# A change to a kernel

A Trainium2 kernel in raw Bass. Each change is traced through the code before it is run; then its result is given, and at the end why.

## The inputs

From the reference program:

~~~python
D_MODEL = 1024
BATCH = 1
SEQ = 1024
DEPTH = 2
HEAD_DIM = 64
N_HEADS_A = D_MODEL // (2 * HEAD_DIM)
N_HEADS_B = D_MODEL // (2 * HEAD_DIM)
WIDTH_A = N_HEADS_A * HEAD_DIM
WIDTH_B = N_HEADS_B * HEAD_DIM
MIX_WIDTH = WIDTH_A + WIDTH_B
IN_COLS_A = 4 * WIDTH_A
IN_COLS = IN_COLS_A + 3 * WIDTH_B
D_DECAY_LORA = 64
D_AAA_LORA = 64
D_GATE_LORA = 128
DILATED_PAIRS = ((128, 1), (512, 4), (2048, 16))
ROPE_THETA = 10000.0
N_FOURIER_GROUPS = 8
FOURIER_GROUP = D_MODEL // N_FOURIER_GROUPS
D_FF = ((8 * D_MODEL // 3 + 127) // 128) * 128
N_EVEN = (DEPTH + 1) // 2
N_ODD = DEPTH // 2
RMS_EPS = 1e-6
LNX_EPS = 64e-5
L2_EPS = 1e-12
NEG_BIG = -1e30
F32 = jnp.float32
kernel_name = 'hybrid_rwkv7_dilated_fnet_block'
_drawn_inputs = setup_inputs
def setup_inputs(seed: int = 0) -> dict:
    key = jax.random.key(seed)
    ks = jax.random.split(key, 26)
    nrm = lambda k, shape, s: jax.random.normal(k, shape, F32) * s
    ident3 = lambda k, C, n: jnp.broadcast_to(jnp.array([0.0, 1.0, 0.0], F32)[None, :, None], (n, 3, C)) + nrm(k, (n, 3, C), 0.2)
    return {
        'x': nrm(ks[0], (BATCH, SEQ, D_MODEL), 1.0),
        'c': nrm(ks[1], (BATCH, D_MODEL), 1.0),
        'ada_w': nrm(ks[2], (DEPTH, D_MODEL, 6 * D_MODEL), D_MODEL ** -0.5),
        'ada_b': nrm(ks[3], (DEPTH, 6 * D_MODEL), 0.02),
        'norm_g': 1.0 + nrm(ks[4], (DEPTH, 4, D_MODEL), 0.05),
        'mix_in': nrm(ks[5], (N_EVEN, D_MODEL, IN_COLS), D_MODEL ** -0.5),
        'mix_conv': ident3(ks[6], IN_COLS_A, N_EVEN),
        'rwkv_w0': jax.random.uniform(ks[7], (N_EVEN, 2, WIDTH_A), F32, -6.0, -1.0),
        'rwkv_w1': nrm(ks[8], (N_EVEN, 2, WIDTH_A, D_DECAY_LORA), WIDTH_A ** -0.5),
        'rwkv_w2': nrm(ks[9], (N_EVEN, 2, D_DECAY_LORA, WIDTH_A), 0.1 * D_DECAY_LORA ** -0.5),
        'rwkv_a0': nrm(ks[10], (N_EVEN, 2, WIDTH_A), 0.5),
        'rwkv_a1': nrm(ks[11], (N_EVEN, 2, WIDTH_A, D_AAA_LORA), WIDTH_A ** -0.5),
        'rwkv_a2': nrm(ks[12], (N_EVEN, 2, D_AAA_LORA, WIDTH_A), 0.5 * D_AAA_LORA ** -0.5),
        'rwkv_g1': nrm(ks[13], (N_EVEN, WIDTH_A, D_GATE_LORA), WIDTH_A ** -0.5),
        'rwkv_g2': nrm(ks[14], (N_EVEN, D_GATE_LORA, WIDTH_A), D_GATE_LORA ** -0.5),
        'rwkv_k_k': 0.85 + nrm(ks[15], (N_EVEN, WIDTH_A), 0.1),
        'rwkv_k_a': 1.0 + nrm(ks[16], (N_EVEN, WIDTH_A), 0.1),
        'rwkv_r_k': nrm(ks[17], (N_EVEN, N_HEADS_A, HEAD_DIM), 0.1),
        'rwkv_lnx_w': 1.0 + nrm(ks[18], (N_EVEN, WIDTH_A), 0.05),
        'rwkv_lnx_b': nrm(ks[19], (N_EVEN, WIDTH_A), 0.02),
        'mix_out': nrm(ks[20], (N_EVEN, MIX_WIDTH, D_MODEL), MIX_WIDTH ** -0.5),
        'fnet_w': nrm(ks[21], (N_ODD, D_MODEL, D_MODEL), D_MODEL ** -0.5),
        'ffn_up': nrm(ks[22], (DEPTH, D_MODEL, 2 * D_FF), D_MODEL ** -0.5),
        'ffn_conv': ident3(ks[23], 2 * D_FF, DEPTH),
        'ffn_down': nrm(ks[24], (DEPTH, D_FF, D_MODEL), D_FF ** -0.5),
    }
def setup_inputs(seed=0):
    import zlib
    import numpy as np
    out = dict(_drawn_inputs(seed))
    spreads = {}
    factors = {'rwkv_w1': 8.0, 'rwkv_w2': 8.0, 'rwkv_lnx_w': 5.297, 'rwkv_lnx_b': 29.067}
    for name, (base, spread) in spreads.items():
        noise = np.random.default_rng([zlib.crc32(name.encode()), seed]).standard_normal(out[name].shape)
        drawn = base * np.exp(spread * noise) if base else spread * noise
        out[name] = __import__('jax').numpy.asarray(drawn.astype(out[name].dtype))
    for name, factor in factors.items():
        out[name] = (out[name] * factor).astype(out[name].dtype)
    return out
~~~

## The kernel

This version passes the check below. Parts that the changes do not touch are left out, as marked.

~~~python
from contextlib import ExitStack
import math
import numpy as np
import concourse.bass as bass
from concourse import mybir
F32 = mybir.dt.float32
F32R = mybir.dt.float32r
U32 = mybir.dt.uint32
ALU = mybir.AluOpType
ACT = mybir.ActivationFunctionType
AX = mybir.AxisListType
P = 128
D = 1024
S = 1024
KT = D // P
TT = S // P
HALF = 512
HD = 64
NH = 8
WA = NH * HD
DFF = ((8 * D // 3 + 127) // 128) * 128
FT = DFF // P
# ... lines 23 to 35 left out
    def sb(self, name, shape, dt=F32):
        return self.ctx.enter_context(self.nc.sbuf_tensor(f"{self.name}_{name}", shape, dt))
    def ps(self, name, shape, dt=F32):
        return self.ctx.enter_context(self.nc.psum_tensor(f"{self.name}_{name}", shape, dt))
    def sem(self, name):
        self.sems.append(self.nc.alloc_semaphore(f"{self.name}_{name}"))
        return self.sems[-1]
# ... lines 43 to 50 left out
        self.eng, self.sem, self.n, self.base = eng, sem, 0, 0
# ... lines 52 to 125 left out
        self.nc, self.slots = nc, slots
# ... lines 127 to 142 left out
        ins = self.nc.vector.scalar_tensor_tensor(self.acc[:, slot, :], self.w[:, slot, k, :], self.silu[:, k:k + 1],
                                                  self.acc[:, slot, :] if k else self.bpad[:, slot, :], ALU.mult, ALU.add)
# ... lines 145 to 154 left out
def norm_to_features(nc, name, x_src, norm_row, mod_row, at, consts, h_hi, h_lo):
    ident = consts["ident"]
    with ExitStack() as ctx:
# ... lines 158 to 196 left out
        def _(pool):
# ... lines 198 to 201 left out
            for n, (half, f) in enumerate(steps):
# ... lines 203 to 206 left out
                span = slice(half * HALF, (half + 1) * HALF)
# ... lines 208 to 210 left out
        def _(dve):
            def low_part(n):
                half, f = steps[n]
                span = slice(half * HALF, (half + 1) * HALF)
# ... lines 215 to 246 left out
def split_products(nc, out, a_hi, a_lo, b_hi, b_lo, first, last):
    nc.tensor.matmul(out, a_hi, b_hi, start=first, stop=False)
    nc.tensor.matmul(out, a_hi, b_lo, start=False, stop=False)
    return nc.tensor.matmul(out, a_lo, b_hi, start=False, stop=last)
def project_qkv(nc, mix_in, h_hi, h_lo, consts, rope_cos, rope_sin, qk_d, v_d, ada_w, ada_b, mod_d):
# ... lines 252 to 254 left out
    with ExitStack() as ctx:
# ... lines 256 to 258 left out
        w_hi = s.sb("w_hi", [P, 2, KT, WA], F32R)
        w_lo = s.sb("w_lo", [P, 2, KT, WA], F32R)
# ... lines 261 to 464 left out
def project_convolved(nc, mix_in, conv_cols, h_hi, h_lo, z_d, ada_w, ada_b, mod_d, consts):
# ... lines 466 to 468 left out
    with ExitStack() as ctx:
        s = Scope(nc, ctx, "za")
        w_raw = s.sb("w_raw", [P, B, KT, P])
        w_hi = s.sb("w_hi", [P, 2, KT, P], F32R)
        w_lo = s.sb("w_lo", [P, 2, KT, P], F32R)
# ... lines 474 to 571 left out
        def _(pe):
# ... lines 573 to 578 left out
            with pe.Fori(0, M // B) as i:
                for j in range(B):
                    pe.wait_ge(lo_done, i * B + (j + 1))
                    pe.wait_ge(conv_done, i * B + (j + 1))
                    for half in range(2):
                        span = slice(half * HALF, (half + 1) * HALF)
# ... lines 585 to 768 left out
def lora_hidden(nc, z_d, w1, a1, g1, tw, ta, tg):
    KU = WA // P
    with ExitStack() as ctx:
# ... lines 772 to 775 left out
        u_loaded, w_loaded, mm_done, out_done = s.sem("u_loaded"), s.sem("w_loaded"), s.sem("mm_done"), s.sem("out_done")
# ... lines 777 to 785 left out
        def _(pe):
            pe.wait_ge(w_loaded, 80)
            pe.wait_ge(u_loaded, 16)
            for i in range(3):
                for half in range(2):
                    span = slice(half * HALF, (half + 1) * HALF)
# ... lines 792 to 805 left out
def prepare_recurrence(nc, z_d, w2, a2, g2, tab, consts, tw, ta, tg, lw_d, aa_d, kk_d, bon_d, gate_d, vr_d):
# ... lines 807 to 809 left out
    with ExitStack() as ctx:
# ... lines 811 to 869 left out
        def _(pe):
            mm = nc.tensor.matmul
            def product(n, lhs, rhs):
                for half in range(2):
                    span = slice(half * HALF, (half + 1) * HALF)
# ... lines 875 to 877 left out
            for f in range(KU):
# ... lines 879 to 889 left out
                for half in range(2):
                    span = slice(half * HALF, (half + 1) * HALF)
# ... lines 892 to 906 left out
        def _(act):
            A = nc.scalar.activation
            def key(f):
# ... lines 910 to 914 left out
                A(sq[:, f % 2, :], kk[:, f, :], ACT.Square).then_inc(sq_done, 1)
            def rate(f):
                act.wait_ge(asum, f + 1)
                act.wait_ge(rest_set, 1)
                A(both[:, f % 2, :], both[:, f % 2, :], ACT.Identity, scale=vec[:, K_A, f:f + 1], bias=rest[:, f:f + 1]).then_inc(rated, 1)
            for f in range(KU):
                key(f)
                for i, at in enumerate((W0, A0, W0 + 1, A0 + 1)):
# ... lines 923 to 927 left out
                    A(out[:, place(f, i), :], result(f * NA + i), ACT.Sigmoid, bias=vec[:, at, f:f + 1]).then_inc(act_read, 1)
# ... lines 929 to 932 left out
                A(gate[:, f % 2, :], result(f * NA + NA - 1), ACT.Copy).then_inc(act_read, 1)
                act.wait_ge(rv_loaded[f], 32)
                A(vr[:, f % 2, ::-1], v[:, f, :], ACT.Copy).then_inc(vr_done, 1)
# ... lines 936 to 939 left out
            A(root[:, :], ps_sq[:, :], ACT.Sqrt, bias=eps[:, 0:1]).then_inc(root_in, 1)
# ... lines 941 to 979 left out
def recurrence(nc, z_d, vr_d, lw_d, aa_d, kk_d, tab, consts, ff, ysum):
# ... lines 981 to 984 left out
    with ExitStack() as ctx:
# ... lines 986 to 1055 left out
        def _(sp):
# ... lines 1057 to 1059 left out
            for m in range(NPAIR):
                for g in range(2):
# ... lines 1062 to 1066 left out
                    span = tokens_of(g, m)
                    for dst, src in ((lw, lw_d[g]), (aa, aa_d[g]), (kx, z_d[KU:2 * KU]), (kk, kk_d), (rx, z_d[0:KU])):
                        sp.dma_start(dst[g][:, :, :], src[:, :, span].rearrange("f p t -> p f t")).then_inc(f_loaded[g], 16)
# ... lines 1070 to 1223 left out
        def _(act):
            A = nc.scalar.activation
            def tokens(g, m):
                for c in range(2):
                    act.wait_ge(turned[g], 4 * m + c + 1)
                    A(xn[g][:, :, c::2, 2 * CH:3 * CH], bank(g, c).rearrange("p (f h e) -> p h f e", f=KU, h=2), ACT.Copy).then_inc(tok_c[g], 1)
                act.wait_ge(turned[g], 4 * m + 3)
                A(units(rz[g][:, :, 0:CH]), bank(g, 2).rearrange("p (f h e) -> p h f e", f=KU, h=2), ACT.Copy).then_inc(tok_c[g], 1)
                act.wait_ge(turned[g], 4 * m + 4)
                for c in range(2):
                    src = bank(g, 3)[other(c), :].rearrange("p (f h e) -> p h f e", f=KU, h=2)
                    A(units(wv[g][other(c), c, :, :]), src, ACT.Copy).then_inc(tok_c[g], 1)
            def values(g, m):
                act.wait_ge(mv_done[g], m + 1)
                A(rz[g][:, :, CH:2 * CH], bank(g, 2).rearrange("p (u e) -> p u e", u=UN), ACT.Copy).then_inc(mv_c[g], 1)
            def level_u(g, m, i):
                b = LEVELS[i]
                act.wait_ge(u_done[g], NL * m + i + 1)
                if i == 0:
                    A(U[g][:, :, :], bank(g, 1).rearrange("p (u e) -> p u e", u=UN), ACT.Copy).then_inc(u_c[g], 1)
                else:
                    A(cols(U[g][:, :, :], b, 1), narrow(g, 1, b), ACT.Copy).then_inc(u_c[g], 1)
            def solved(g, m):
                act.wait_ge(z_done[g], m + 1)
                both_banks = pb[:, 4 * g + 2:4 * g + 4, :].rearrange("p h (f n) -> p h f n", f=KU)
                A(units(zt[g][:, :, :]), both_banks[:, :, :, 0:CH], ACT.Copy).then_inc(z_c[g], 1)
                for c in range(2):
                    A(units(wv[g][side(c), c, :, :]), both_banks[side(c), :, :, CH:2 * CH], ACT.Copy).then_inc(z_c[g], 1)
            def out(g, m, c):
                n = 2 * m + c
                act.wait_ge(step_done[g], n + 1)
                A(ysum[:, g, :, n * CH:(n + 1) * CH], bank(g, 2 * c + 1)[:, 0:KU * CH].rearrange("p (f t) -> p f t", f=KU), ACT.Copy).then_inc(y_c[g], 1)
# ... lines 1256 to 1263 left out
            def f_exps(g, m):
# ... lines 1265 to 1269 left out
                A(e1[g][:, :, :], cc[g][:, :, :], ACT.Exp, scale=DECAY).then_inc(f_exp[g], 1)
                act.wait_ge(f_before[g], m + 1)
                A(lw[g][:, :, :], lw[g][:, :, :], ACT.Exp, scale=DECAY).then_inc(f_exp[g], 1)
                A(cc[g][:, :, :], cc[g][:, :, :], ACT.Exp, scale=-DECAY).then_inc(f_exp[g], 1)
# ... lines 1274 to 1324 left out
        def _(dve):
# ... lines 1326 to 1384 left out
            def f_centre(g, m):
# ... lines 1386 to 1390 left out
                V.tensor_tensor(halves(cc[g][:, :, :]), halves(cc[g][:, :, :]), mids[g][:, :, :].unsqueeze(3).broadcast_to([P, KU, 2, CH]),
                                ALU.subtract).then_inc(f_centred[g], 1)
            def f_shift(g, m):
                dve.wait_ge(f_centred[g], m + 1)
                V.tensor_tensor(lw[g][:, :, :], cc[g][:, :, :], lw[g][:, :, :], ALU.subtract).then_inc(f_before[g], 1)
# ... lines 1396 to 1444 left out
def finish_recurrence(nc, tab, consts, ysum, bon_d, gate_d, ya_d):
    vec, heads = consts["vec"], consts["heads"]
    LNW, LNB = 7, 8
    with ExitStack() as ctx:
# ... lines 1449 to 1471 left out
        def _(dve):
# ... lines 1473 to 1481 left out
            for half in range(2):
                span = slice(half * HALF, (half + 1) * HALF)
                V.reciprocal(root[:, span], root[:, span]).then_inc(rstd_done, 1)
# ... lines 1485 to 1542 left out
def gather_mixed(nc, ya_d, yb_d, consts, y_hi, y_lo):
    ident = consts["ident"]
    KU = WA // P
    with ExitStack() as ctx:
# ... lines 1547 to 1551 left out
        a_loaded, b_loaded, turned, copied, hi_done, lo_done = (s.sem(n) for n in (
# ... lines 1553 to 1555 left out
        def _(sp):
            sp.dma_start(yb[:, :, :], yb_d.rearrange("(t p) n -> p t n", p=P)).then_inc(b_loaded, 16)
            sp.dma_start(ya[:, :, :], ya_d.rearrange("(t p) s -> p t s", p=P)).then_inc(a_loaded, 16)
# ... lines 1559 to 1575 left out
        def _(act):
            act.wait_ge(a_loaded, 16)
            for f in range(KU):
                nc.scalar.activation(y_hi[:, f, :], ya[:, f, :], ACT.Copy).then_inc(hi_done, 1)
            for f in range(KU):
                act.wait_ge(copied, 2 * f + 2)
                nc.scalar.activation(y_hi[:, KU + f, :], y32[:, f, :], ACT.Copy).then_inc(hi_done, 1)
        @block.gpsimd
        def _(pool):
            for f in range(2 * KU):
                pool.wait_ge(hi_done, f + 1)
                src = ya[:, f, :] if f < KU else y32[:, f - KU, :]
                nc.gpsimd.tensor_tensor(y_lo[:, f, :], src, y_hi[:, f, :].bitcast(F32), ALU.subtract).then_inc(lo_done, 1)
class Tail:
# ... lines 1590 to 1631 left out
        self.nc.scalar.activation(self.sq, y, ACT.Square, accum_out=self.ss[:, t:t + 1]).then_inc(self.ss_done, 1)
# ... lines 1633 to 1642 left out
    def scale_x(self, act, t):
# ... lines 1644 to 1646 left out
        self.nc.scalar.activation(self.xs[t % len(self.xs)], self.x[t % self.XS], ACT.Copy, scale=self.rstd2[:, t:t + 1]).then_inc(self.xs_done, 1)
    def high_part(self, act, t):
        act.wait_ge(self.h32_done, t + 1)
        self.nc.scalar.activation(self.h_hi[:, :, t * P:(t + 1) * P], self.h32[t % len(self.h32)], ACT.Copy).then_inc(self.hi_done, 1)
# ... lines 1651 to 1684 left out
    def low_part(self, pool, t):
        pool.wait_ge(self.hi_done, t + 1)
        span = slice(t * P, (t + 1) * P)
        self.nc.gpsimd.tensor_tensor(self.h_lo[:, :, span], self.h32[t % len(self.h32)], self.h_hi[:, :, span].bitcast(F32), ALU.subtract).then_inc(self.lo_done, 1)
# ... lines 1689 to 1702 left out
def project_residual(nc, name, w_rows, x_src, x_dst, gate_row, norm_row, columns, consts, h_hi, h_lo, f):
    w_v = w_rows.rearrange("(t p) n -> t p n", p=P)
    with ExitStack() as ctx:
        s = Scope(nc, ctx, name)
        w_raw = s.sb("w_raw", [P, 3, D])
        w_hi = s.sb("w_hi", [P, KT, D], F32R)
        w_lo = s.sb("w_lo", [P, KT, D], F32R)
# ... lines 1710 to 1736 left out
        def _(act):
            for k in range(KT):
                act.wait_ge(raw_loaded[k % 3], 16 * (k // 3 + 1))
                nc.scalar.activation(w_hi[:, k, :], w_raw[:, k % 3, :], ACT.Copy).then_inc(hi_done, 1)
# ... lines 1741 to 1749 left out
        def _(pool):
            tail.set_eps()
            for k in range(KT):
                pool.wait_ge(hi_done, k + 1)
                nc.gpsimd.tensor_tensor(w_lo[:, k, :], w_raw[:, k % 3, :], w_hi[:, k, :].bitcast(F32), ALU.subtract).then_inc(lo_done, 1)
# ... lines 1755 to 1773 left out
        def _(pe):
            for t in range(TT):
                if t >= 2:
                    pe.wait_ge(tail.y_scaled, t - 1)
                for half in range(2):
                    span = slice(half * HALF, (half + 1) * HALF)
                    for k in range(KT):
                        if t == 0 and half == 0:
                            pe.wait_ge(lo_done, k + 1)
                        ins = split_products(nc, ps[:, t % 2, span], h_hi[:, k, t * P:(t + 1) * P], h_lo[:, k, t * P:(t + 1) * P],
                                             w_hi[:, k, span], w_lo[:, k, span], k == 0, k == KT - 1)
                ins.then_inc(mm_done, 1)
                if t:
                    tail.turn(pe, t - 1)
# ... lines 1788 to 1800 stand in the diff
    with ExitStack() as ctx:
        s = Scope(nc, ctx, name)
        u_raw = s.sb("u_raw", [P, 2, 2, KT, P])
        u_s = s.sb("u_s", [P, HK, P])
# ... lines 1805 to 1824 stand in the diff
        tail = Tail(nc, s, consts, gate_row, norm_row, x_src, x_dst, columns, None, None, dict(
            gate=rows[:, 0, :], norm=rows[:, 1, :], sq=rows[:, 2, :], sq2=rows[:, 3, :], x=[h["x"][:, j, :] for j in range(4)],
            xs=[y[:, t, :] for t in range(TT)], h32=[y[:, t, :].rearrange("p (f c) -> p f c", c=P) for t in range(TT)], ps=[turned]), False)
        block = s.block()
        def side(g):
            return ps[(PLAIN - 1 - g) % 2 if g < PLAIN else 0]
        def bank(g, x, half):
            return side(g)[:, 2 * x + half, :]
        def both(g, x):
            return flat(side(g)[:, 2 * x:2 * x + 2, :])
        in_m1, in_m6, in_m7 = (ps[1][:, j, :] for j in range(3))
        def raw(g, x, k):
            return u_raw[:, g % 2, x, k * HK:(k + 1) * HK, :]
        def quarter(part, k, half):
            return part[:, k * HK:(k + 1) * HK, half * HALF:(half + 1) * HALF]
        def of_f(k, half):
            return f[:, half * HK:(half + 1) * HK, k * HALF:(k + 1) * HALF]
# ... lines 1842 to 1848 left out
        def source(g, i):
            if g < PLAIN:
                return raw(g, (VAL, GATE, VAL, GATE)[i], i // 2)
            return (raw(g, GATE, 0), raw(g, GATE, 0), raw(g, VAL, 0), u_s[:, :, :], raw(g, VAL, 1), raw(g, GATE, 1), u_s[:, :, :])[i]
        def part_of(q):
            return GROUPS[q // FT], q % FT
        SPLITS = [q for q in range(NQ) if q < FT or q % FT not in KEPT]
        RINGED = [q for q in range(NQ) if q % FT not in KEPT]
        kept = [h_lo[:, j, :] for j in range(KT)] + [h_hi[:, j, :] for j in range(HK, KT)]
        def weights(q):
# ... lines 1859 to 1866 stand in the diff
            if q % FT == FT - 1:
                eng.wait_ge(tile_done, GROUPS[q // FT][-1] + 1)
            else:
                eng.wait_ge(k_done, q - q // FT + 1)
        @block.sync
        def _(sp):
            def load_up(g):
# ... lines 1874 to 1880 stand in the diff
            def load_part(q):
# ... lines 1882 to 1896 stand in the diff
                if g:
                    store_act(g - 1)
                if g + 2 < NG:
                    load_up(g + 2)
            if PLAIN < NG:
                sp.wait_ge(tlo_done, 4)
# ... lines 1903 to 1913 stand in the diff
                    tail.load_x(sp, (k - 9) // 3)
                if q == 20:
                    tail.load_rows(sp)
                    if follows:
# ... lines 1918 to 1926 stand in the diff
            tail.all_stored(sp)
        @block.scalar
        def _(act):
# ... lines 1930 to 1936 stand in the diff
                    act.wait_ge(s_done, 4 * (g - PLAIN) + (None, 3, 2, 1, None, None, 4)[i])
                A(u_hi[:, n % RING], source(g, i), ACT.Copy).then_inc(uhi_done, 1)
            def ahead(n):
                if n < ITEMS:
                    g = n // 4 if n < 4 * PLAIN else PLAIN + (n - 4 * PLAIN) // 7
                    split(g, n - first(g))
            def split_sum(i):
                act.wait_ge(t_done, (1, 3, 2, 4)[i])
                if i == 3:
                    act.wait_ge(umm_done, first(PLAIN) - 2)
                A(tokens(split_t(i, 0)), features(of_f(*T_AT[i])), ACT.Copy).then_inc(thi_done, 1)
            def middle(g, x):
                if g < PLAIN:
                    act.wait_ge(umm_done, first(g) + 4 - x)
                elif x == VAL:
                    act.wait_ge(c21_done, g - PLAIN + 1)
                else:
                    act.wait_ge(c12_done, g - PLAIN + 1)
                if g and x == VAL:
                    act.wait_ge(glu_done, g)
                if g and x == GATE:
                    act.wait_ge(act_stored, 16 * g)
                A(z[:, x, :], both(g, x), ACT.Copy, scale=conv_cols[:, 1, g + x * FT:g + x * FT + 1]).then_inc(mid_done, 1)
            def gelu(g):
# ... lines 1961 to 1975 stand in the diff
                n = first(g)
                if g < PLAIN:
                    for i in range(4):
                        ahead(n + i + RING)
                        if g and i == 0:
                            gelu(g - 1)
                        if PLAIN < NG and g == 0 and i >= 1:
                            split_sum((1, 0, 2)[i - 1])
                        if PLAIN < NG and g == PLAIN - 1 and i == 2:
                            split_sum(3)
                        if i == 2:
                            middle(g, VAL)
                        if g == NG - 1 and i in (1, 2):
                            split_part(i - 1)
                    middle(g, GATE)
                else:
                    act.wait_ge(umm_done, n + 1)
                    A(m1[:, :], in_m1, ACT.Copy).then_inc(m1_done, 1)
                    ahead(n + RING)
                    ahead(n + 1 + RING)
                    gelu(g - 1)
                    if g == NG - 1:
                        split_part(0)
                        split_part(1)
                    for i in range(2, 5):
                        ahead(n + i + RING)
                    middle(g, VAL)
                    for i in range(5, 7):
                        ahead(n + i + RING)
                    middle(g, GATE)
            split_part(2)
            gelu(NG - 1)
            for q in range(3, NQ):
                split_part(q)
                p, k = divmod(q, FT)
# ... lines 2011 to 2016 stand in the diff
                        if k == 6 + 5 * i and follows:
# ... lines 2018 to 2024 stand in the diff
            for i, t in enumerate(GROUPS[-1]):
                act.wait_ge(tile_done, t + 1)
                tail.square(act, t, slots[i])
            if follows:
                for t in GROUPS[-1]:
                    tail.square_x(act, t)
                    tail.scale_x(act, t)
                for t in GROUPS[-1]:
                    tail.features_above(act, t, KT // 2)
        @block.gpsimd
        def _(pool):
            G = nc.gpsimd
            tail.set_eps()
            def low(g, i):
                n = first(g) + i
                pool.wait_ge(uhi_done, n + 1)
                G.tensor_tensor(u_lo[:, n % RING], source(g, i), u_hi[:, n % RING].bitcast(F32), ALU.subtract).then_inc(ulo_done, 1)
            for g in range(NG):
                if g < PLAIN:
                    for i in range(4):
# ... lines 2045 to 2051 stand in the diff
                G.tensor_tensor(raw(g, VAL, 0), raw(g, GATE, 0), raw(g, VAL, 0), ALU.subtract).then_inc(s_done, 1)
                low(g, 0)
                pool.wait_ge(s_done, m + 2)
                pool.wait_ge(ulo_done, n + 1)
                G.tensor_tensor(raw(g, GATE, 0), u_s[:, :, :], raw(g, GATE, 0), ALU.subtract).then_inc(s_done, 1)
                pool.wait_ge(s_done, m + 3)
                for i in range(1, 5):
                    low(g, i)
                pool.wait_ge(ulo_done, n + 4)
                G.tensor_tensor(u_s[:, :, :], raw(g, GATE, 1), raw(g, GATE, 0), ALU.subtract).then_inc(s_done, 1)
# ... lines 2062 to 2065 left out
        def _(dve):
            V = nc.vector
            def sums_of_features():
                b11, b12, b21, b22 = of_f(0, 0), of_f(0, 1), of_f(1, 0), of_f(1, 1)
                V.tensor_tensor(b11, b12, b11, ALU.subtract).then_inc(t_done, 1)
                dve.wait_ge(t_done, 1)
                V.tensor_tensor(b12, b22, b12, ALU.subtract).then_inc(t_done, 1)
                dve.wait_ge(t_done, 2)
                V.tensor_tensor(b22, b22, b11, ALU.subtract).then_inc(t_done, 1)
                dve.wait_ge(t_done, 3)
                V.tensor_tensor(b21, b21, b22, ALU.subtract).then_inc(t_done, 1)
            def low_sum(i, count):
                dve.wait_ge(thi_done, count)
                V.tensor_tensor(tokens(split_t(i, 1)), features(of_f(*T_AT[i])), tokens(split_t(i, 0)).bitcast(F32),
                                ALU.subtract).then_inc(tlo_done, 1)
            def convolve(g, x):
                n = 2 * g + 1 - x
                dve.wait_ge(mid_done, n + 1)
                c = g + x * FT
# ... lines 2085 to 2087 left out
                V.scalar_tensor_tensor(z[:, x, 0:S - 1], both(g, x)[:, 1:S], conv_cols[:, 2, c:c + 1], z[:, x, 0:S - 1],
                                       ALU.mult, ALU.add).then_inc(conv_done, 1)
            def product(g):
                dve.wait_ge(conv_done, 2 * g + 2)
                dve.wait_ge(gelu_done, g + 1)
                V.tensor_tensor(z[:, GATE, :], z[:, GATE, :], z[:, VAL, :], ALU.mult).then_inc(glu_done, 1)
            def split_part(q):
                n = len(part_of(q)[0]) * P
                if q in SPLITS:
# ... lines 2097 to 2105 stand in the diff
                n, m = first(g), g - PLAIN
                if g < PLAIN:
                    if g:
                        product(g - 1)
                    if g == NG - 1:
                        split_part(0)
                        split_part(1)
                    if g == PLAIN - 1 and PLAIN < NG:
                        low_sum(3, 4)
                    convolve(g, VAL)
                    if g == 0 and PLAIN < NG:
                        low_sum(1, 1)
                    convolve(g, GATE)
                    if g == 0 and PLAIN < NG:
                        low_sum(0, 2)
                        low_sum(2, 3)
                else:
                    dve.wait_ge(umm_done, n + 2)
                    dve.wait_ge(m1_done, m + 1)
                    V.tensor_tensor(u2[:, :], in_m6, m1[:, :], ALU.add).then_inc(u2_done, 1)
                    dve.wait_ge(umm_done, n + 3)
                    dve.wait_ge(u2_done, 2 * m + 1)
                    V.tensor_tensor(u3[:, :], in_m7, u2[:, :], ALU.add).then_inc(u3_done, 1)
                    product(g - 1)
                    if g == NG - 1:
                        split_part(0)
                        split_part(1)
                    dve.wait_ge(umm_done, n + 4)
                    V.tensor_tensor(u2[:, :], bank(g, VAL, 1), u2[:, :], ALU.add).then_inc(u2_done, 1)
                    dve.wait_ge(u2_done, 2 * m + 2)
                    dve.wait_ge(u3_done, m + 1)
                    V.tensor_tensor(bank(g, VAL, 1), bank(g, VAL, 1), u3[:, :], ALU.add).then_inc(c22_done, 1)
                    dve.wait_ge(umm_done, n + 5)
                    V.tensor_tensor(bank(g, VAL, 0), bank(g, VAL, 0), u3[:, :], ALU.add).then_inc(c21_done, 1)
                    convolve(g, VAL)
                    dve.wait_ge(umm_done, n + 6)
                    V.tensor_tensor(bank(g, GATE, 0), bank(g, GATE, 0), m1[:, :], ALU.add).then_inc(c11_done, 1)
                    dve.wait_ge(umm_done, n + 7)
                    V.tensor_tensor(bank(g, GATE, 1), bank(g, GATE, 1), u2[:, :], ALU.add).then_inc(c12_done, 1)
                    convolve(g, GATE)
            split_part(2)
            product(NG - 1)
            for q in range(3, NQ):
                split_part(q)
                p, k = divmod(q, FT)
                if q == FT:
# ... lines 2152 to 2154 left out
                if p:
                    for i, t in enumerate(GROUPS[p - 1]):
# ... lines 2157 to 2164 left out
            for i, t in enumerate(GROUPS[-1]):
# ... lines 2166 to 2168 left out
            if follows:
                for t in GROUPS[-1]:
                    tail.invert_x(dve, t)
                for t in GROUPS[-1]:
                    tail.features(dve, t, KT // 2)
        @block.tensor
        def _(pe):
            def times(out, n, b_hi, b_lo, begin=True, end=True):
                for k in range(HK):
                    ins = split_products(nc, out, u_hi[:, n % RING, k, :], u_lo[:, n % RING, k, :], b_hi[:, k, :], b_lo[:, k, :],
                                         begin and k == 0, end and k == HK - 1)
# ... lines 2180 to 2184 left out
            def plain(g):
                for i in range(4):
                    n, x, k = first(g) + i, (VAL, GATE)[i % 2], i // 2
                    pe.wait_ge(ulo_done, n + 1)
# ... lines 2189 to 2192 left out
                    ins.then_inc(umm_done, 1)
            def seven(g):
                n, m = first(g), g - PLAIN
                pe.wait_ge(ulo_done, n + 1)
                if m == 0:
                    pe.wait_ge(conv_done, 2 * (PLAIN - 1))
                else:
                    pe.wait_ge(m1_done, m)
                times(in_m1, n, *b(0, 0)).then_inc(umm_done, 1)
                pe.wait_ge(ulo_done, n + 2)
# ... lines 2203 to 2206 left out
                times(in_m6, n + 1, *of_t(1)).then_inc(umm_done, 1)
                pe.wait_ge(ulo_done, n + 3)
                if m:
                    pe.wait_ge(u3_done, m)
                times(in_m7, n + 2, *of_t(2)).then_inc(umm_done, 1)
                pe.wait_ge(ulo_done, n + 4)
                pe.wait_ge(conv_done, 2 * g - 1)
                times(bank(g, VAL, 1), n + 3, *of_t(0)).then_inc(umm_done, 1)
                pe.wait_ge(ulo_done, n + 5)
                times(bank(g, VAL, 0), n + 4, *of_t(3)).then_inc(umm_done, 1)
                pe.wait_ge(ulo_done, n + 6)
                pe.wait_ge(conv_done, 2 * g)
                times(bank(g, GATE, 0), n + 5, *b(1, 0)).then_inc(umm_done, 1)
                pe.wait_ge(ulo_done, n + 7)
                times(bank(g, GATE, 1), n + 6, *b(1, 1)).then_inc(umm_done, 1)
            def down(q):
                tiles, k = part_of(q)
                w_hi, w_lo = weights(q)
                pe.wait_ge(dlo_done, splits_to(q))
                pe.wait_ge(alo_done, q + 1)
                for i, t in enumerate(tiles):
                    if k == 0 and (q < FT or i >= len(GROUPS[q // FT - 1])):
                        pe.wait_ge(conv_done, 2 * NG - 1 if i == 2 else 2 * (NG - 1))
                        if PLAIN < NG:
                            pe.wait_ge(u3_done, NG - PLAIN)
                    elif k == 0:
# ... lines 2233 to 2239 stand in the diff
                    elif i == len(tiles) - 1:
                        ins.then_inc(k_done, 1)
            for g in range(NG):
                if g < PLAIN:
                    plain(g)
                else:
                    seven(g)
            for q in range(NQ):
                down(q)
                p, k = divmod(q, FT)
                if p and follows:
                    for i, t in enumerate(GROUPS[p - 1]):
                        if k == 7 + 5 * i:
                            if t == 0:
                                pe.wait_ge(conv_done, 2 * NG)
                            tail.turn(pe, t, True)
            if follows:
                for t in GROUPS[-1]:
                    tail.turn(pe, t, True)
def fourier(nc, tab, y, h_hi, h_lo, room):
    H, Q = S // 2, S // 4
    EV, OD, NS, ND = 0, 1, 2, 3
    GR, QT = KT, Q // P
    WE = Q + 2
    at = [0, WE, WE + Q, WE + 2 * Q]
    with ExitStack() as ctx:
# ... lines 2266 to 2288 left out
        def _(act):
            A = nc.scalar.activation
            for half in range(2):
                act.wait_ge(mid_mm, half + 1)
                A(mid[:, 4 * half:4 * half + 4, :].rearrange("p f c -> p (f c)"), ps_mid[:, :], ACT.Copy).then_inc(mid_done, 1)
            def copy_uv(g):
# ... lines 2295 to 2297 left out
                A(uv[:, g % 2], ps_uv[:, g % 2], ACT.Copy).then_inc(uv_done, 1)
            copy_uv(0)
            for g in range(GR):
# ... lines 2301 to 2306 left out
                A(e[:, g % 2, WE:WE + Q], ps_e[:, 1, 0:Q], ACT.Copy).then_inc(e_copied, 1)
                act.wait_ge(f_done, g + 1)
                A(h_hi[:, g, :], f32[:, g % 2, :], ACT.Copy).then_inc(f_hi_done, 1)
        @block.gpsimd
        def _(pool):
            G = nc.gpsimd
            for g in range(GR):
                pool.wait_ge(f_hi_done, g + 1)
                G.tensor_tensor(h_lo[:, g, :], f32[:, g % 2, :], h_hi[:, g, :].bitcast(F32), ALU.subtract).then_inc(f_lo_done, 1)
        @block.vector
        def _(dve):
            V = nc.vector
            tiles = y[:, :, :].rearrange("p t (f c) -> p f t c", c=P)
# ... lines 2320 to 2353 left out
        def _(pe):
# ... lines 2355 to 2364 left out
            def over_tokens(g):
# ... lines 2366 to 2370 left out
                for i, out in ((EV, ps_e[:, 0, 0:WE]), (OD, ps_e[:, 1, 0:Q]), (NS, ps_o[:, 1, :]), (ND, ps_o[:, 0, :])):
                    span = slice(at[i], at[i] + (WE if i == EV else Q))
# ... lines 2373 to 2511 left out
                h["d_raw"] = fs.sb("d_raw", [P, 3, D])
                h["d_hi"], h["d_lo"] = (fs.sb(n, [P, 2, D], F32R) for n in ("d_hi", "d_lo"))
# ... lines 2514 to 2549 left out
~~~

## The check

Each version is built for the chip and then run in the instruction-level simulator with its race detector on. The run must end, and the outputs must be finite and agree with the reference within bounds. A version can fail by a data race, a semaphore race, a deadlock, NaN or inf, wrong values, a read of memory that it has not written, or a refusal by the build. The simulator fills memory that was never written with NaN and refuses most reads of bytes that still belong to an earlier tile.

## Change 1, to the kernel above

~~~diff
--- before.py
+++ after.py
@@ -1788,13 +1788,15 @@
             tail.turn(pe, TT - 1)
 PLAIN = 2
 GROUPS = ((0, 1, 2), (3, 4, 5), (6, 7))
-KEPT = (3, 7, 10, 13, 16, 19)
+KEPT = (3, 7, 11, 15, 19)
 def conv_glu(nc, name, up_w, down_w, conv_cols, h, consts, x_src, x_dst, gate_row, norm_row, columns, act_d):
-    NG, HK, NQ, RING = FT, KT // 2, len(GROUPS) * FT, 3
+    NG, HK, NQ, RING, RAWS = FT, KT // 2, len(GROUPS) * FT, 3, 7
     up_v = up_w.rearrange("(t p) (m c) -> m p t c", p=P, c=P)
     down_v = down_w.rearrange("(m p) n -> m p n", p=P)
     h_hi, h_lo, f, tx, y, d_raw, d_hi, d_lo, rows = (h[n] for n in ("hi", "lo", "f", "tx", "y", "d_raw", "d_hi", "d_lo", "rows"))
     follows = columns is not None
+    def flat(t):
+        return t.rearrange("p a b -> p (a b)")
     def first(g):
         return 4 * min(g, PLAIN) + 7 * max(g - PLAIN, 0)
     ITEMS = first(NG)
@@ -1805,20 +1807,18 @@
         u_hi, u_lo = s.sb("u_hi", [P, RING, HK, P], F32R), s.sb("u_lo", [P, RING, HK, P], F32R)
         m1, u2, u3 = (s.sb(n, [P, HALF]) for n in ("m1", "u2", "u3"))
         z = s.sb("z", [P, 2, S])
-        a_raw = s.sb("a_raw", [P, 3, 3 * P])
-        a_hi, a_lo = s.sb("a_hi", [P, 2, 3 * P], F32R), s.sb("a_lo", [P, 2, 3 * P], F32R)
+        a_raw3 = s.sb("a_raw", [P, 3, 3 * P])
+        a_hi2, a_lo2 = s.sb("a_hi", [P, 2, 3 * P], F32R), s.sb("a_lo", [P, 2, 3 * P], F32R)
         ps = [s.ps(f"ps{j}", [P, 4, HALF]) for j in range(2)]
-        u_loaded = [s.sem(f"u_loaded{j}") for j in range(2)]
-        d_loaded = [s.sem(f"d_loaded{j}") for j in range(3)]
-        a_loaded = [s.sem(f"a_loaded{j}") for j in range(3)]
+        u_loaded = [[s.sem(f"u_loaded{j}{x}") for x in range(2)] for j in range(2)]
+        d_loaded = [s.sem(f"d_loaded{j}") for j in range(RAWS)]
+        a_loaded = [s.sem(f"a_loaded{j}") for j in range(RAWS)]
         (uhi_done, ulo_done, umm_done, s_done, t_done, thi_done, tlo_done, m1_done, u2_done, u3_done, c22_done, c21_done, c11_done, c12_done,
          mid_done, left_done, conv_done, gelu_done, glu_done, act_stored, dhi_done, dlo_done, ahi_done, alo_done, k_done, tile_done,
          evicted) = (s.sem(n) for n in (
              "uhi_done", "ulo_done", "umm_done", "s_done", "t_done", "thi_done", "tlo_done", "m1_done", "u2_done", "u3_done", "c22_done",
              "c21_done", "c11_done", "c12_done", "mid_done", "left_done", "conv_done", "gelu_done", "glu_done", "act_stored", "dhi_done", "dlo_done",
              "ahi_done", "alo_done", "k_done", "tile_done", "evicted"))
-        def flat(t):
-            return t.rearrange("p a b -> p (a b)")
         GATE, VAL = 0, 1
         slots = [flat(ps[1][:, 0:2, :]), flat(ps[1][:, 2:4, :]), flat(ps[0][:, 2:4, :])]
         turned = flat(ps[0][:, 0:2, :]).rearrange("p (f c) -> p f c", c=P)
@@ -1859,8 +1859,12 @@
             if q % FT in KEPT:
                 j = KEPT.index(q % FT)
                 return kept[2 * j], kept[2 * j + 1]
-            j = RINGED.index(q) % 2
-            return d_hi[:, j, :], d_lo[:, j, :]
+            j = RINGED.index(q) % 3
+            return (d_hi[:, j, :], d_lo[:, j, :]) if j < 2 else (kept[2 * len(KEPT)], kept[2 * len(KEPT) + 1])
+        d_raws = [d_raw[:, j, :] for j in range(3)] + [u_raw[:, j, x].rearrange("p t c -> p (t c)") for j in range(2) for x in range(2)]
+        a_raws = [a_raw3[:, j, :] for j in range(3)] + [flat(u_s), m1, u2, u3]
+        a_his = [a_hi2[:, 0, :], a_hi2[:, 1, :], flat(u_hi[:, 0])]
+        a_los = [a_lo2[:, 0, :], a_lo2[:, 1, :], flat(u_lo[:, 0])]
         def splits_to(q):
             return sum(1 for r in SPLITS if r <= q)
         def after(eng, q):
@@ -1874,7 +1878,7 @@
                 if g >= 2:
                     sp.wait_ge(ulo_done, first(g - 1))
                 for x in (VAL, GATE):
-                    sp.dma_start(u_raw[:, g % 2, x], up_v[g + x * FT]).then_inc(u_loaded[g % 2], 16)
+                    sp.dma_start(u_raw[:, g % 2, x], up_v[g + x * FT]).then_inc(u_loaded[g % 2][x], 16)
             def store_act(g):
                 sp.wait_ge(glu_done, g + 1)
                 sp.dma_start(act_d[g], z[:, GATE, :]).then_inc(act_stored, 16)
@@ -1882,15 +1886,15 @@
                 tiles, k = part_of(q)
                 if q in SPLITS:
                     j = SPLITS.index(q)
-                    if j >= 3:
-                        sp.wait_ge(dlo_done, j - 2)
-                    sp.dma_start(d_raw[:, j % 3, :], down_v[k]).then_inc(d_loaded[j % 3], 16)
-                if q >= 3:
-                    sp.wait_ge(alo_done, q - 2)
+                    if j >= RAWS:
+                        sp.wait_ge(dlo_done, j - RAWS + 1)
+                    sp.dma_start(d_raws[j % RAWS], down_v[k]).then_inc(d_loaded[j % RAWS], 16)
+                if q >= RAWS:
+                    sp.wait_ge(alo_done, q - RAWS + 1)
                 if q < FT:
                     sp.wait_ge(act_stored, 16 * (k + 1))
                 n = len(tiles) * P
-                sp.dma_start(a_raw[:, q % 3, 0:n], act_d[k, :, tiles[0] * P:tiles[0] * P + n]).then_inc(a_loaded[q % 3], 16)
+                sp.dma_start(a_raws[q % RAWS][:, 0:n], act_d[k, :, tiles[0] * P:tiles[0] * P + n]).then_inc(a_loaded[q % RAWS], 16)
             load_up(0)
             load_up(1)
             for g in range(NG - 1):
@@ -1903,11 +1907,14 @@
             for q in range(3):
                 load_part(q)
             store_act(NG - 2)
-            for q in range(3, 6):
+            sp.wait_ge(ulo_done, ITEMS)
+            if PLAIN < NG:
+                sp.wait_ge(c12_done, NG - PLAIN)
+            for q in range(3, RAWS):
                 load_part(q)
             store_act(NG - 1)
             sp.wait_ge(umm_done, ITEMS)
-            for q in range(6, NQ):
+            for q in range(RAWS, NQ):
                 load_part(q)
                 p, k = divmod(q, FT)
                 if p == 0 and k in (9, 12, 15, 18):
@@ -1918,9 +1925,9 @@
                         tail.load_columns(sp)
                 if p:
                     for i, t in enumerate(GROUPS[p - 1]):
-                        if k == 8 + 5 * i:
+                        if k == 11 + 5 * i:
                             tail.store_x(sp, t)
-                        if k == 11 + 5 * i and t + 4 < TT:
+                        if k == min(13 + 5 * i, FT - 1) and t + 4 < TT:
                             tail.load_x(sp, t + 4)
             for t in GROUPS[-1]:
                 tail.store_x(sp, t)
@@ -1930,7 +1937,8 @@
             A = nc.scalar.activation
             def split(g, i):
                 n = first(g) + i
-                act.wait_ge(u_loaded[g % 2], 32 * (g // 2 + 1))
+                x = (VAL, GATE, VAL, GATE)[i] if g < PLAIN else GATE
+                act.wait_ge(u_loaded[g % 2][x], 16 * (g // 2 + 1))
                 if n >= RING:
                     act.wait_ge(umm_done, n - RING + 1)
                 if g >= PLAIN and i in (1, 2, 3, 6):
@@ -1961,15 +1969,17 @@
                 act.wait_ge(conv_done, 2 * g + 2)
                 A(z[:, GATE, :], z[:, GATE, :], ACT.Gelu_apprx_tanh).then_inc(gelu_done, 1)
             def split_part(q):
-                if q >= 2:
-                    after(act, q - 2)
+                if q == 2:
+                    act.wait_ge(umm_done, ITEMS)
+                if q >= 3:
+                    after(act, q - 3)
                 if q in SPLITS:
                     j = SPLITS.index(q)
-                    act.wait_ge(d_loaded[j % 3], 16 * (j // 3 + 1))
-                    A(weights(q)[0], d_raw[:, j % 3, :], ACT.Copy).then_inc(dhi_done, 1)
-                act.wait_ge(a_loaded[q % 3], 16 * (q // 3 + 1))
+                    act.wait_ge(d_loaded[j % RAWS], 16 * (j // RAWS + 1))
+                    A(weights(q)[0], d_raws[j % RAWS], ACT.Copy).then_inc(dhi_done, 1)
+                act.wait_ge(a_loaded[q % RAWS], 16 * (q // RAWS + 1))
                 n = len(part_of(q)[0]) * P
-                A(a_hi[:, q % 2, 0:n], a_raw[:, q % 3, 0:n], ACT.Copy).then_inc(ahi_done, 1)
+                A(a_his[q % 3][:, 0:n], a_raws[q % RAWS][:, 0:n], ACT.Copy).then_inc(ahi_done, 1)
             for n in range(RING):
                 ahead(n)
             for g in range(NG):
@@ -2011,6 +2021,7 @@
                 if p:
                     for i, t in enumerate(GROUPS[p - 1]):
                         if k == 2 + 5 * i:
+                            act.wait_ge(evicted, t + 1)
                             tail.square(act, t, y[:, t, :])
                         if k == 4 + 5 * i and follows:
                             tail.square_x(act, t)
@@ -2018,7 +2029,7 @@
                             tail.scale_x(act, t)
                         if k == 8 + 5 * i and follows:
                             tail.features_above(act, t, KT // 2)
-                if k == 0 and p:
+                if k == 1 and p:
                     for i, t in enumerate(GROUPS[p - 1]):
                         act.wait_ge(tile_done, t + 1)
                         A(y[:, t, :], slots[i], ACT.Copy).then_inc(evicted, 1)
@@ -2045,7 +2056,8 @@
                         low(g, i)
                     continue
                 n, m = first(g), 4 * (g - PLAIN)
-                pool.wait_ge(u_loaded[g % 2], 32 * (g // 2 + 1))
+                for x in range(2):
+                    pool.wait_ge(u_loaded[g % 2][x], 16 * (g // 2 + 1))
                 pool.wait_ge(ulo_done, n)
                 G.tensor_tensor(u_s[:, :, :], raw(g, VAL, 0), raw(g, VAL, 1), ALU.add).then_inc(s_done, 1)
                 pool.wait_ge(s_done, m + 1)
@@ -2097,9 +2109,9 @@
                     j = SPLITS.index(q)
                     w_hi, w_lo = weights(q)
                     dve.wait_ge(dhi_done, j + 1)
-                    V.tensor_tensor(w_lo, d_raw[:, j % 3, :], w_hi.bitcast(F32), ALU.subtract).then_inc(dlo_done, 1)
+                    V.tensor_tensor(w_lo, d_raws[j % RAWS], w_hi.bitcast(F32), ALU.subtract).then_inc(dlo_done, 1)
                 dve.wait_ge(ahi_done, q + 1)
-                V.tensor_tensor(a_lo[:, q % 2, 0:n], a_raw[:, q % 3, 0:n], a_hi[:, q % 2, 0:n].bitcast(F32), ALU.subtract).then_inc(alo_done, 1)
+                V.tensor_tensor(a_los[q % 3][:, 0:n], a_raws[q % RAWS][:, 0:n], a_his[q % 3][:, 0:n].bitcast(F32), ALU.subtract).then_inc(alo_done, 1)
             if PLAIN < NG:
                 sums_of_features()
             for g in range(NG):
@@ -2233,7 +2245,7 @@
                         pe.wait_ge(evicted, GROUPS[q // FT - 1][i] + 1)
                     for half in range(2):
                         span = slice(half * HALF, (half + 1) * HALF)
-                        ins = split_products(nc, slots[i][:, span], a_hi[:, q % 2, i * P:(i + 1) * P], a_lo[:, q % 2, i * P:(i + 1) * P],
+                        ins = split_products(nc, slots[i][:, span], a_his[q % 3][:, i * P:(i + 1) * P], a_los[q % 3][:, i * P:(i + 1) * P],
                                              w_hi[:, span], w_lo[:, span], k == 0, k == FT - 1)
                     if k == FT - 1:
                         ins.then_inc(tile_done, 1)
~~~

### Trace

1. Hunks in order.
- Constants: `KEPT` shrinks from 6 to 5 entries, `RAWS` = 7, and `flat` moves up.
- Declarations: a_raw/a_hi/a_lo are renamed. `u_loaded` becomes 2x2 semaphores, and `d_loaded` and `a_loaded` become 7 each.
- `weights`: a three-slot ring whose third slot is `kept[10]`, `kept[11]`. `d_raws` adds the four u_raw quarters, `a_raws` adds u_s, m1, u2, u3, and `a_his`/`a_los` add slot 0 of u_hi/u_lo.
- SP: per-x load semaphores, seven-deep part loads, new waits on ulo_done and c12_done, and later store_x/load_x points.
- ACT: per-x wait, `after(q - 3)`, a umm_done wait at q == 2, eviction at k == 1, and an evicted wait before square.
- Pool waits for both loads. DVE and PE use the new operand lists.

2. Sizes. DFF = 22*128, so FT = NG = 22, NQ = 66, and ITEMS = 8 + 7*20 = 148. `kept` has 8 + 4 = 12 entries. Five kept parts use 0..9, and the ring uses 10 and 11, which are `h_hi[:, 6]` and `h_hi[:, 7]`. No overlap. No tensor grows. Ten semaphores are added; this block names 27 + 4 + 14 = 45 besides Tail's, against the 256 the Trainium skill gives. Scope's release code is left out.

3. Shapes. `u_raw[:, j, x]` is [P, 8, 128], flat 1024, the size of `down_v[k]`. u_s and u_hi[:, 0] flatten to 512, and m1, u2, u3 are 512 wide; n is at most 384. The new hi/lo operands are F32R like the old ones, and the raws are F32. `flat(u_s)` rearranges the tensor itself rather than a slice of it. `ya_d.rearrange(...)` and `act_d[...]` use passed-in objects whose kind is not printed, so this is a small open build risk, not a shown fault.

4. Per-x load waits. For g < 2 the order (VAL, GATE, VAL, GATE) equals the order in `source`. For g >= 2 ACT waits for GATE only, yet i = 2 and i = 4 read VAL. Is VAL landed? At i = 1 ACT already waited `s_done` 4m + 3, and Pool increments that only after waiting for both `u_loaded[g % 2][x]`. The i = 4 read comes later on the same queue, so it is covered. Counts: g = 2 expects 32 on slot 0, one 16 per load; g = 21 expects 176 = 16*11 on slot 1. A reload waits `ulo_done` first(g-1), after both earlier loads were waited for, so increments of two loads do not mix.

5. Raw slots 3..6. Do the old users end before the DMAs? SP waits `ulo_done` 148. Pool's last low follows uhi_done 148, and ACT's i = 6 split waited s_done 4m + 4. That ends every read of u_raw and u_s on both engines, and every Pool write of them. For m1, u2, u3, SP waits `c12_done` 20. DVE's c12 reads u2 after c11 read m1 and c21/c22 read u3. VectorE is strict FIFO by the Trainium skill's TensorE material, but issue alone is not completion. `middle(g, GATE)` already waits c12_done, not c11_done, and reads the bank written by c11, so the same completion dependence is part of the passing pattern; independently, the pipeline flush after each DVE op puts c11's reading before c12's start. ACT's write of m1 is ordered through m1_done, which DVE waits. Closed.

6. Can SP's new waits form a cycle? Before them, SP has loaded parts 0..2 and run `store_act(20)`. ACT at g = 21 needs glu_done 21 and act_stored 336, both available. ACT and DVE run parts 0 and 1 from loaded buffers. PE's seven(21) needs conv_done 42 at most. Hence ulo_done reaches 148 and c12_done reaches 20 without parts 3..6. `store_act(21)` then waits glu_done 22; gelu(21) follows split_part(2), which needs only part 2 and umm_done 148. No cycle.

7. Seven-deep reuse. q = 7: `dlo_done` >= 1 and `alo_done` >= 1 free slot 0. For q < 22, SPLITS.index(q) = q. q = 22 is not kept, j = 22, waits dlo_done 16, which frees j = 15 in slot 1; loaded count 16*4 = 64. q = 25 is kept and loads only activations. q = 65: alo_done >= 59 frees part 58, slot 2, count 16*10. SP, ACT and DVE agree.

8. Split ring. q = 0, 1 use the old slots. q = 2 writes u_hi[:, 0] and h_hi[:, 6]; ACT waits umm_done 148, the last PE read of both. DVE writes u_lo[:, 0] and h_hi[:, 7] after ahi/dhi. q = 3 waits k_done 1 and overwrites part 0's activations. Weight ring: removing kept entries only moves the third predecessor further back, to q - 3 or earlier, and PE completes in order. Example q = 24: `after(21)` waits tile_done 3. q = 25: after(22) waits k_done 22 - 1 + 1 = 22, matching 21 increments in pass 0 plus one. Closed.

9. Eviction at k == 1. PE at q = 22 waits alo_done 23, then evicted 1. ACT reaches the eviction after split_part(22) and (23); the latter waits after(20), k_done 21, already met. Part 23 needs alo_done 17. tile_done 1..3 come from q = 21. So no deadlock, and slots are not restarted before being copied. square(t) is at k = 2 with evicted t + 1, satisfied by the same queue earlier. Pass 2 gives evicted 4..6 likewise, with only slots 0 and 1 reused.

10. SP's tail moves. Stores at k = 11, 16, 21, loads at k = 13, 18, 21. Could SP block on work needing unloaded parts? The old stores sat at 8, 13, 18, so their producers run with parts up to those k; later points are safer. At k = 21 with i = 2, the loop calls store_x(2) before load_x(6), which reuses x slot 2. Does load_x wait for that store and for scale_x at k = 16? SP may now be six parts ahead (alo_done >= 15 within the pass), so its position gives no cover. The Trainium skill says DMAs on one queue are not ordered; for scale_x's read on ACT, only a wait inside load_x serves. Its body is left out. With loads of x 4, 5, 6 at k = 13, 18, 21 of pass 1, all precede pass 2's use; x 7 comes at k = 13 of pass 2, before its final group.

11. DVE and PE lines: `d_raws[j % RAWS]`, `a_raws[q % RAWS]`, `a_his[q % 3]` have the same indices as ACT. PE waits dlo_done splits_to(q) and alo_done q + 1, so reads follow writes.

12. Weighing. The riskiest new access is the DMA into u_raw/u_s/m1/u2/u3, closed by `ulo_done, ITEMS` and `c12_done, NG - PLAIN`; next is part 2 over h_hi and u_hi, closed by `umm_done, ITEMS`. What stays open is Tail's unprinted load_x wait and the rearrange of `u_s`. No printed line shows a fault, so the forecast is a pass.

Verdict before the run: it passes the check (chance of passing: 80 in 100).

### Result

The version passed the check. It also gave the right result on a Trainium2 chip.

## Why change 1 passed

A near version failed with a data race:

~~~text
RaceCondition: Single-core race (core 0)
READ(y0_y) without proper synchronization with prior op WRITE(y0_y) which is Activation instruction #1061, but this READ is only synchronized with Activation instructions through #1056.
Prior Instruction I-16841 : ACT Activation wait:S[cg0_tile_done]>=1 out=[dt.float32@y0_y_set:[[8192, 128], [1, 1024]]] in=[dt.float32@cg0_ps1_set:[[2048, 128], [1, 1024]], 0, 1, 0] func=ActivationFunctionType.Copy  update:S[cg0_evicted]++1
[cut]
~~~

From that version to this one:

~~~diff
--- before.py
+++ after.py
@@ -2022,4 +2022,5 @@
                     for i, t in enumerate(GROUPS[p - 1]):
                         if k == 2 + 5 * i:
+                            act.wait_ge(evicted, t + 1)
                             tail.square(act, t, y[:, t, :])
                         if k == 4 + 5 * i and follows:
~~~

The easiest break is ACT reading its own output. At `k == 1` ACT writes `A(y[:, t, :], slots[i], ACT.Copy).then_inc(evicted, 1)`, and at k == 2 the first tile of the group is read by `tail.square(act, t, y[:, t, :])`. The line between them is `act.wait_ge(evicted, t + 1)`. Queue order on ScalarE does not order a read after a write. The message requires synchronization here, and the Trainium skill's VectorE page reports a stale accumulator read on ScalarE without a semaphore.

The near version lacks only that wait. Its message names the Copy into `y0_y` with `wait:S[cg0_tile_done]>=1` and `update:S[cg0_evicted]++1`, so tile 0. The reader is not named; it is likely that square.

Before the change no direct wait was needed. Eviction stood at k == 0, and `split_part(24)` waited `after(act, 22)`, k_done 22. PE reaches that count only after part 22 has waited evicted 1 to 3. Now `after(act, q - 3)` at q = 24 waits tile_done 3, which says nothing about the evictions. For i = 1 and 2, reads at k = 7 and 12 come after later `after` waits that do cover them.

The first reuse of the borrowed buffers (u_raw, u_s, m1, u2, u3, slot 0 of u_hi/u_lo, `h_hi[:, 6]` and `h_hi[:, 7]`) is held by `sp.wait_ge(ulo_done, ITEMS)`, the c12_done wait and `act.wait_ge(umm_done, ITEMS)`.

The trace in hindsight. The forecast was right, but step 9 met the deciding wait only as a possible deadlock: "satisfied by the same queue earlier". That is true, yet it never asked what the wait protects, and step 12 ranked the raw-buffer DMAs as riskiest instead. The recounted numbers (148 items, 45 semaphores, k_done 22, alo_done 59) hold.

Step 5 is weakly supported: "the pipeline flush after each DVE op puts c11's reading before c12's start". The Trainium skill adds that a next op that is not held starts earlier, and leaning on `middle` leans on passing code. The pass leaves no race reported there.

Step 10 rested on the left-out body of load_x, and step 3 on the `u_s` rearrange. The build and the pass settle the rearrange and show no load_x fault.

To carry over. When a ring deepens or a copy moves later, check each same-engine read of that copy for a semaphore wait that still covers it, since a wait on an older part may have carried the ordering through another engine.
